# A change to a kernel

A Trainium2 kernel in Tile. Each change is traced through the code before it is run; then its result is given, and at the end why.

## The inputs

From the reference program:

~~~python
D_MODEL = 1024
BATCH = 1
SEQ = 512
DEPTH = 1
CONV_WIDTH = 512
CONV_K = 31
HGRN_HEADS = 4
HGRN_DK = 128
HGRN_DV = 128
HGRN_KW = HGRN_HEADS * HGRN_DK
HGRN_VW = HGRN_HEADS * HGRN_DV
CHUNK = 64
MEM_LEN = 256
XA_HEADS = 4
XA_HEAD_DIM = D_MODEL // XA_HEADS
N_GROUPS = 4
EXPERTS_PER_GROUP = 8
N_EXPERTS = N_GROUPS * EXPERTS_PER_GROUP
TOP_K = 2
D_FF = 512
EPS = 1e-6
ROUTER_BIAS_SCALE = 0.01
_COLS = (CONV_WIDTH, CONV_WIDTH, HGRN_KW, HGRN_KW, HGRN_VW, HGRN_VW, D_MODEL, D_MODEL)
IN_COLS = sum(_COLS)
SPLITS = [sum(_COLS[:i]) for i in range(1, len(_COLS))]
kernel_name = 'hybrid_conv_hgrn2_xattn_hmoe_layer'
_drawn_inputs = setup_inputs
def setup_inputs(seed: int = 0) -> dict:
    key = jax.random.key(seed)
    ks = iter(jax.random.split(key, 32))
    def nrm(shape, fan_in):
        return jax.random.normal(next(ks), shape, jnp.float32) * (fan_in ** -0.5)
    def gain(shape):
        return 1.0 + 0.02 * jax.random.normal(next(ks), shape, jnp.float32)
    def small(shape, scale):
        return scale * jax.random.normal(next(ks), shape, jnp.float32)
    L = DEPTH
    return {
        'x': jax.random.normal(next(ks), (BATCH, SEQ, D_MODEL), jnp.float32),
        'mem': jax.random.normal(next(ks), (BATCH, MEM_LEN, D_MODEL), jnp.float32),
        'norm_mix_g': gain((L, D_MODEL)),
        'w_in': nrm((L, D_MODEL, IN_COLS), D_MODEL),
        'conv_w': nrm((L, CONV_K, CONV_WIDTH), CONV_K),
        'conv_b': small((L, CONV_WIDTH), 0.02),
        'conv_ln_g': gain((L, CONV_WIDTH)),
        'conv_ln_b': small((L, CONV_WIDTH), 0.02),
        'conv_w_out': nrm((L, CONV_WIDTH, D_MODEL), CONV_WIDTH),
        'hgrn_lb_logits': small((L + 1, HGRN_KW), 0.5),
        'hgrn_onorm_g': gain((L, HGRN_DV)),
        'hgrn_w_out': nrm((L, HGRN_VW, D_MODEL), HGRN_VW),
        'w_mix_out': nrm((L, D_MODEL, D_MODEL), D_MODEL),
        'norm_xa_g': gain((L, D_MODEL)),
        'norm_mem_g': gain((L, D_MODEL)),
        'xa_w_q': nrm((L, D_MODEL, D_MODEL), D_MODEL),
        'xa_w_k': nrm((L, D_MODEL, D_MODEL), D_MODEL),
        'xa_w_v': nrm((L, D_MODEL, D_MODEL), D_MODEL),
        'xa_w_o': nrm((L, D_MODEL, D_MODEL), D_MODEL),
        'norm_ffn_g': gain((L, D_MODEL)),
        'router_group_w': nrm((L, D_MODEL, N_GROUPS), D_MODEL),
        'router_group_b': small((L, N_GROUPS), ROUTER_BIAS_SCALE),
        'router_expert_w': nrm((L, D_MODEL, N_EXPERTS), D_MODEL),
        'router_expert_b': small((L, N_EXPERTS), ROUTER_BIAS_SCALE),
        'moe_w_gate': nrm((L, N_EXPERTS, D_MODEL, D_FF), D_MODEL),
        'moe_w_up': nrm((L, N_EXPERTS, D_MODEL, D_FF), D_MODEL),
        'moe_w_down': nrm((L, N_EXPERTS, D_FF, D_MODEL), D_FF),
        'final_norm_g': gain((D_MODEL,)),
    }
def setup_inputs(seed=0):
    import zlib
    import numpy as np
    out = dict(_drawn_inputs(seed))
    spreads = {}
    factors = {'norm_mix_g': 3.029,
     'conv_b': 2.827,
     'conv_ln_g': 12.345,
     'conv_ln_b': 14.28,
     'hgrn_onorm_g': 5.244,
     'norm_xa_g': 8.0,
     'norm_mem_g': 4.897,
     'router_group_b': 44.264,
     'router_expert_b': 38.504,
     'final_norm_g': 9.73,
     'norm_ffn_g': 8.0}
    for name, (base, spread) in spreads.items():
        noise = np.random.default_rng([zlib.crc32(name.encode()), seed]).standard_normal(out[name].shape)
        drawn = base * np.exp(spread * noise) if base else spread * noise
        out[name] = jnp.asarray(drawn.astype(out[name].dtype))
    for name, factor in factors.items():
        out[name] = (out[name] * factor).astype(out[name].dtype)
    return out
~~~

## The kernel

This version passes the check below. Parts that the changes do not touch are left out, as marked.

~~~python
from contextlib import ExitStack
import numpy as np
import concourse.bacc as bacc
import concourse.bass as bass
import concourse.tile as tile
from concourse import bass_utils, mybir
from concourse._compat import with_exitstack
from concourse.bass import ds
F32 = mybir.dt.float32
F32R = mybir.dt.float32r
BF16 = mybir.dt.bfloat16
I32 = mybir.dt.int32
U8 = mybir.dt.uint8
AF = mybir.ActivationFunctionType
OP = mybir.AluOpType
AX = mybir.AxisListType
PSUM = bass.MemoryType.PSUM
SP, ACT, DVE = mybir.EngineType.SP, mybir.EngineType.Activation, mybir.EngineType.DVE
# ... lines 19 to 21 left out
D = 1024
NB = 4
# ... lines 24 to 27 left out
NE = 32
FF = 512
LEVELS = (64, 32, 16, 8, 4, 2, 1)
NST = 4
# ... lines 32 to 53 left out
def pe_cost(out, kw):
    n = free_size(out)
    if kw.get("lhsT") is not None and kw["lhsT"].dtype == F32R:
        return 0.42 * n if n >= 256 else 213
    return 1.68 * n if kw.get("lhsT") is not None else 110
@with_exitstack
def tile_layer(ctx, tc, x, mem, norm_mix_g, w_in, conv_w, conv_b, conv_ln_g, conv_ln_b, conv_w_out,
# ... lines 61 to 67 left out
    V, S, G, PE = meters
# ... lines 69 to 76 left out
    const = ctx.enter_context(tc.tile_pool(name="const", bufs=1))
    keep = ctx.enter_context(tc.tile_pool(name="keep", bufs=1))
    pool = ctx.enter_context(tc.tile_pool(name="pool", bufs=3))
    psum = ctx.enter_context(tc.tile_pool(name="psum", bufs=8, space=PSUM))
    ctx.enter_context(tc.manual_schedule())
    def unit(name, dt=F32):
        return pool.tile([128, 2048], dt, name=name, tag="u", bufs=16)
    def side(name):
        return pool.tile([128, 1024], F32, name=name, tag="x", bufs=2)
    def q4(name, dt=F32, tag="o"):
        return pool.tile([128, 1024], dt, name=name, tag=tag, bufs=4 if tag == "o" else 3)
# ... lines 88 to 90 left out
    def plan_t(w, c0, ncols, nk):
        for c in range(c0, c0 + ncols, 256):
            for k in range(0, nk, 4):
                plan.append((w, k, 4, c, 256))
    def plan_n(w, c0, ncols):
        for c in range(c0, c0 + ncols, 512):
            for k in range(0, 8, 2):
                plan.append((w, k, 2, c, 512))
    raws, splits, used = [], [], [0]
    RAW, SPL, WIDE = 4, 3, 16
    extra = []
    def push_raw():
        i = len(raws)
        w, k, nk, c, n = plan[i]
        if i < WIDE:
            if i % 2 == 0:
                raws.append(unit("raw2"))
            else:
                raws.append(raws[i - 1])
# ... lines 110 to 115 left out
        raw = pool.tile([128, 1024], F32, name="raw", tag="raw", bufs=2)
        nc.sync.dma_start(out=raw.rearrange("p (k c) -> p k c", k=nk),
                          in_=w[k * 128:(k + nk) * 128, c:c + n].rearrange("(k p) c -> p k c", p=128))
        raws.append(raw)
    def push_split(lo_eng=None):
# ... lines 121 to 124 left out
        hi, lo = q4("wh", F32R, "wh"), q4("wl", F32R, "wl")
        raw = raws[i][:, i % 2 * 1024:][:, :1024] if i < WIDE else raws[i]
        S.copy(out=hi, in_=raw)
        (lo_eng or (V if i < WIDE and i % 2 else G)).tensor_tensor(out=lo, in0=raw, in1=hi.bitcast(F32), op=OP.subtract)
        splits.append(tuple(t.rearrange("p (k c) -> p k c", k=nk) for t in (hi, lo)))
# ... lines 130 to 153 left out
    def step(t):
        try:
            t[1] = next(t[0]) or 0
# ... lines 157 to 160 left out
    def drain(t=None):
        while threads if t is None else t in threads:
            step(t or threads[0])
    def start_thread(gen):
        t = [gen, 0]
        threads.append(t)
# ... lines 167 to 173 left out
        PE.matmul(ps, lhsT=a[0], rhs=b[0], start=start, stop=False)
        PE.matmul(ps, lhsT=a[0], rhs=b[1], start=False, stop=False)
        PE.matmul(ps, lhsT=a[1], rhs=b[0], start=False, stop=stop)
    def gemm_t(ncols, nk, act, n, evac, parts=1, mid=None):
        for c in range(0, ncols, 256):
            pss = [bank("pt") for _ in range(2)]
            ws = []
            for kh in range(nk // 4):
                ws.append(chunk(SPL if parts == 1 else 2))
# ... lines 183 to 205 left out
    def gemm_n(act, blocks, evac, stagger=False, mid=None, after={}):
        pss = [bank("pn") for _ in range(blocks)]
# ... lines 208 to 212 left out
        for j in range(2 if stagger else 4):
            w = chunk()
            for b in range(blocks):
# ... lines 216 to 221 left out
        if stagger:
            ws = [chunk(2), chunk(2)]
            for b in range(blocks):
                for j in range(2):
                    part(2 + j, ws[j], b)
                    if j == 0 and b == blocks - 1:
# ... lines 228 to 231 left out
                if b == blocks - 1:
# ... lines 233 to 248 left out
    xs = keep.tile([128, NB, D], F32, name="xs")
    memx = unit("memx").rearrange("p (b d) -> p b d", b=2)
# ... lines 251 to 254 left out
    for _ in range(2):
        push_raw()
    gmix = q4("gmix")
    extra.append(lambda: nc.sync.dma_start(out=gmix, in_=norm_mix_g.to_broadcast([128, D])))
    for b in range(NB):
        extra.append(lambda b=b: nc.sync.dma_start(out=xs[:, b, :], in_=x[b * 128:(b + 1) * 128, :]))
    extra.append(lambda: done.add("x"))
# ... lines 262 to 268 left out
    tmp = unit("tmp")
# ... lines 270 to 272 left out
    G.memset(tmp[:, 128:384], 0.0)
    ident = const.tile([128, 128], F32, name="ident")
    G.affine_select(ident, ones, pattern=[[1, 128]], compare_op=OP.is_equal, fill=0.0, base=0,
                    channel_multiplier=-1)
    identr = const.tile([128, 128], F32R, name="identr")
    V.tensor_copy(out=identr, in_=ident)
    onesr = const.tile([128, 128], F32R, name="onesr")
    V.tensor_copy(out=onesr, in_=ones)
    st = const.tile([128, 96], F32, name="st")
    def rsqrt_steps(v, y, t):
        V.tensor_scalar(y.bitcast(I32), v.bitcast(I32), 1, None, op0=OP.arith_shift_right)
# ... lines 284 to 286 left out
        for _ in range(3):
# ... lines 288 to 293 left out
    def rsqrt(ssq, y, t, n):
        V.tensor_scalar(ssq, ssq, 1.0 / n, EPS, op0=OP.mult, op1=OP.add)
        for _ in rsqrt_steps(ssq, y, t):
            pass
    def rsqrt_col(v, y, t, p):
        V.tensor_scalar(y.bitcast(I32), v.bitcast(I32), 1, None, op0=OP.arith_shift_right)
# ... lines 300 to 302 left out
        V.scalar_tensor_tensor(t, y, v, y, op0=OP.mult, op1=OP.mult)
# ... lines 304 to 306 left out
        V.tensor_tensor(out=y, in0=y, in1=t, op=OP.mult)
        yield
        V.scalar_tensor_tensor(t, y, v, y, op0=OP.mult, op1=OP.mult)
# ... lines 310 to 312 left out
        V.tensor_scalar(p, p, t, 1.875, op0=OP.mult, op1=OP.add)
        yield
        V.tensor_tensor(out=y, in0=y, in1=p, op=OP.mult)
        yield
    def act_pair(name, dt=F32R):
        hi = [unit(name + "h", dt) for _ in range(2)]
        lo = [unit(name + "l", dt) for _ in range(2)]
# ... lines 320 to 324 left out
        ps = bank("px")
# ... lines 326 to 328 left out
        S.copy(out=dst_h, in_=pv)
        V.tensor_tensor(out=dst_l, in0=pv, in1=dst_h.bitcast(F32), op=OP.subtract)
    memT = [unit("memT", F32R).rearrange("p (k t) -> p k t", k=8) for _ in range(2)]
    gmem = tmp[:, 1152:1160]
    pg = bank("pg")
    PE.transpose(pg[:, :8], grow[:8, :128], ident[:8, :8])
    V.tensor_copy(out=gmem, in_=pg[:, :8])
    sq = [q4("sq") for _ in range(2)]
    for b in range(2):
        S.activation(sq[b], memx[:, b, :], AF.Square, accum_out=st[:, 64 + b:65 + b])
    for k in range(8):
# ... lines 340 to 342 left out
        S.activation(memT[0][:, k, :], pk, AF.Copy, scale=gmem[:, k:k + 1])
# ... lines 344 to 347 left out
    rsqrt(st[:, 64:66], st[:, 66:68], st[:, 68:70], D)
    diag, rmem = (tmp[:, c:c + 256] for c in (1280, 1536))
    for b in range(2):
        V.tensor_scalar(diag[:, b * 128:(b + 1) * 128], ident, st[:, 66 + b:67 + b], None, op0=OP.mult)
# ... lines 352 to 354 left out
    for name, ap, n in (("cb", conv_b[0], 4), ("lng", conv_ln_g[0], 4), ("lnb", conv_ln_b[0], 4),
                        ("lb0", hgrn_lb_logits[0], 4), ("lb1", hgrn_lb_logits[1], 4), ("on", hgrn_onorm_g[0], 1),
                        ("ffn", norm_ffn_g[0], 8)):
        small.append((rows[at:at + n, :], ap.rearrange("(r p) -> r p", p=128)))
        vec_at[name] = at
        at += n
    small.append((trows[:TAPS * 4, :], conv_w.rearrange("t (c p) -> (t c) p", p=128)))
    extra.append(lambda: [nc.sync.dma_start(out=a, in_=b) for a, b in small])
# ... lines 363 to 386 left out
    PCo = const.tile([128, 4, 64], F32, name="PCo")
    tli = const.tile([1, 2 * NTL + 1], I32, name="tli")
    def prepare():
        yield from until("x")
        yield 20000
        for b in range(NB):
            sq = q4("sq")
            S.activation(sq, xs[:, b, :], AF.Square, accum_out=st[:, b:b + 1])
        rsqrt(st[:, 0:4], st[:, 4:8], st[:, 8:12], D)
        yield now() + 2500
        for b in range(NB):
            t = q4("xn")
            V.scalar_tensor_tensor(t, xs[:, b, :], st[:, 4 + b:5 + b], gmix, op0=OP.mult, op1=OP.mult)
            yield now()
            for k2 in range(2):
                sl = slice(b * 128, (b + 1) * 128)
                transposed(t, k2 * 4, hT[0][k2][:, :, sl], hT[1][k2][:, :, sl])
# ... lines 404 to 407 left out
        V.tensor_copy(out=vecs, in_=pv[:, :32])
        V.tensor_scalar(taps, pv[:, 128:128 + TAPS * 4], 0.5, None, op0=OP.mult)
        lbe = tmp[:, 384:400]
        V.tensor_tensor(out=lbe[:, 8:12], in0=vec("lb0", 0, 4), in1=vec("lb1", 0, 4), op=OP.max)
        V.tensor_tensor(out=lbe[:, 0:4], in0=vec("lb0", 0, 4), in1=lbe[:, 8:12], op=OP.subtract)
        V.tensor_tensor(out=lbe[:, 4:8], in0=vec("lb1", 0, 4), in1=lbe[:, 8:12], op=OP.subtract)
        S.activation(lbe[:, 0:8], lbe[:, 0:8], AF.Exp)
        V.tensor_tensor(out=lbe[:, 12:16], in0=lbe[:, 0:4], in1=lbe[:, 4:8], op=OP.add)
# ... lines 416 to 423 left out
        G.iota(prow, pattern=[[1, 128]], base=0, channel_multiplier=0)
        G.iota(pcol, pattern=[[0, 128]], base=0, channel_multiplier=1)
        xr = tmp[:, 768:896].bitcast(I32)
        V.tensor_tensor(out=xr, in0=pcol, in1=prow, op=OP.bitwise_xor)
        V.tensor_tensor(out=trib, in0=prow, in1=pcol, op=OP.is_ge)
        caus, half = tmp[:, 896:1024], tmp[:, 1024:1152]
        V.tensor_tensor(out=caus, in0=prow, in1=pcol, op=OP.is_gt)
        yield
        for li, m in enumerate(LEVELS):
            V.scalar_tensor_tensor(half, xr, float(m), caus, op0=OP.is_ge, op1=OP.mult)
            V.scalar_tensor_tensor(masks[:, li, :], xr, float(2 * m), half, op0=OP.is_lt, op1=OP.mult)
        V.tensor_copy(out=masks[:, 7, :], in_=ident)
        V.memset(reset, 1.0)
        for b in range(NB):
# ... lines 438 to 445 left out
        G.iota(it1, pattern=[[1, 128]], base=1, channel_multiplier=0, allow_small_or_imprecise_dtypes=True)
        G.iota(dn, pattern=[[-1, 4]], base=4, channel_multiplier=0, allow_small_or_imprecise_dtypes=True)
        V.tensor_scalar(dn, dn, BIG, None, op0=OP.mult)
        G.iota(e_row, pattern=[[1, 32]], base=0, channel_multiplier=0, allow_small_or_imprecise_dtypes=True)
        G.iota(e_col, pattern=[[0, 1]], base=0, channel_multiplier=1)
        V.tensor_scalar(base, e_row[:64], -1.0, 32.0, op0=OP.mult, op1=OP.add)
        for e in range(NST):
            V.memset(base[:, e:e + 1], 1e6 * (NST - e))
        V.tensor_scalar(kc[:, 6:7].bitcast(I32), e_col[:64], 31, None, op0=OP.bitwise_and)
        V.tensor_copy(out=kc[:, 0:1], in_=kc[:, 6:7].bitcast(I32))
        V.tensor_scalar(kc[:, 2:3], kc[:, 0:1], -1.0, 32.0, op0=OP.mult, op1=OP.add)
        V.tensor_scalar(kc[:, 3:4], kc[:, 0:1], -1e6, 1e6 * NST, op0=OP.mult, op1=OP.add)
        V.tensor_tensor(out=kc[:, 2:3], in0=kc[:, 2:3], in1=kc[:, 3:4], op=OP.max)
        V.memset(R2, 0.0)
        V.tensor_tensor(out=wr, in0=wr, in1=vec("ffn", 0, 8)[:, :, None].to_broadcast([128, 8, 36]), op=OP.mult)
    keyT = unit("keyT").rearrange("p (k t) -> p k t", k=8)
    valN = unit("valN").rearrange("p (b d) -> p b d", b=2)
    start_thread(prepare())
    first_key = []
    def ev_key(i, ps):
        if i == 0:
            first_key.append(ps)
# ... lines 468 to 473 left out
        V.tensor_tensor(out=keyT[:, i, :], in0=ps, in1=rmem, op=OP.mult)
    def ev_val(b, ps):
        S.activation(valN[:, b, c * 512:(c + 1) * 512], ps, AF.Copy, scale=st[:, 66 + b:67 + b])
# ... lines 477 to 480 left out
    def u4(name, dt=F32):
        return unit(name, dt).rearrange("p (c t) -> p c t", c=4)
    Vn2 = [side("Vn").rearrange("p (b v) -> p b v", b=2) for _ in range(2)]
    Vn = [Vn2[b // 2][:, b % 2, :] for b in range(NB)]
    gemm_n(act_h, NB, lambda b, ps: S.copy(out=Vn[b], in_=ps))
    cum, kT, qT = u4("cum"), u4("kT"), u4("qT")
    def ev_f(i, ps):
        S.activation(cum[:, i, :], ps, AF.Tanh, scale=0.5)
# ... lines 489 to 491 left out
    def ev_silu2(dst, name):
        def ev(i, ps):
            S.activation(dst[:, i, :], ps, AF.Tanh, scale=0.5)
# ... lines 495 to 500 left out
    def hgrn_state():
# ... lines 502 to 504 left out
        ssq, y, t = st[:, 16:32], st[:, 32:48], st[:, 48:64]
        sq = q4("sq")
        for b in range(NB):
            po = bank("po")
            for h in range(NH):
                sl = slice(h * 128, (h + 1) * 128)
                PE.matmul(po[:, sl], lhsT=ST[:, b, sl], rhs=Vn[b][:, sl], start=True, stop=b == 0)
                if b:
                    PE.matmul(po[:, sl], lhsT=qe[:, h, b * 128:(b + 1) * 128], rhs=hs[:, h, :],
                              start=False, stop=True)
            if b < NB - 1:
# ... lines 516 to 522 left out
                for h in range(NH):
                    sl = slice(h * 128, (h + 1) * 128)
                    PE.matmul(pst[:, sl], lhsT=kn[:, sl], rhs=Vn[b][:, sl], start=True, stop=True)
# ... lines 526 to 533 left out
            for h in range(NH):
                S.activation(sq[:, :128], oN[:, b, h * 128:(h + 1) * 128], AF.Square,
                             accum_out=ssq[:, b * 4 + h:b * 4 + h + 1])
            yield now()
        rsqrt(ssq, y, t, 4 * 128)
        V.tensor_scalar(y, y, 0.5, None, op0=OP.mult)
        for b in range(NB):
# ... lines 541 to 546 left out
        for h in range(NH):
            ps = bank("pot")
            for b in range(NB):
                PE.transpose(ps[:, b * 128:(b + 1) * 128], oN[:, b, h * 128:(h + 1) * 128], ident)
            V.scalar_tensor_tensor(gT[:, h, :], ps, vec("on", 0), gT[:, h, :], op0=OP.mult, op1=OP.mult)
            S.activation(ohl[0][:, h, :], gT[:, h, :], AF.Copy, scale=0.5)
# ... lines 553 to 555 left out
    def hgrn_scores():
# ... lines 557 to 563 left out
        G.memset(ST, 0.0)
        def scores(li, left, right, at):
            for b in range(NB):
# ... lines 567 to 584 left out
        for li, m in enumerate(LEVELS):
# ... lines 586 to 592 left out
            if prev is None:
# ... lines 594 to 609 left out
        V.tensor_tensor(out=kevb, in0=cvb[:, :, 127:128].to_broadcast([128, 16, 128]), in1=cvb, op=OP.subtract)
        S.activation(ke, ke, AF.Exp)
        yield from scores(6, prev, prev, at)
        V.tensor_copy(out=elast, in_=qe.rearrange("p c (n t) -> p (c n) t", t=128)[:, :, 127])
        V.tensor_tensor(out=qe, in0=qe, in1=qT, op=OP.mult)
        yield
        V.tensor_tensor(out=ke, in0=ke, in1=kT, op=OP.mult)
# ... lines 617 to 623 left out
        ps = bank(name)
# ... lines 625 to 628 left out
    def conv():
# ... lines 630 to 652 left out
        S.activation(mu, pmu, AF.Copy, scale=1.0 / CW)
        sq = u4("sq")
        for c in range(5):
            if c < 4:
                V.tensor_tensor(out=cv[:, c, :], in0=cv[:, c, :], in1=mu, op=OP.subtract)
                S.activation(sq[:, c, :], cv[:, c, :], AF.Square)
# ... lines 659 to 666 left out
        V.tensor_copy(out=v, in_=pvar)
        yield
        V.tensor_scalar(v, v, 1.0 / CW, EPS, op0=OP.mult, op1=OP.add)
        V.tensor_scalar(y.bitcast(I32), v.bitcast(I32), 1, None, op0=OP.arith_shift_right)
        V.tensor_scalar(y.bitcast(I32), y.bitcast(I32), -1.0, float(0x5F3759DF), op0=OP.mult, op1=OP.add)
        yield
        for _ in range(3):
# ... lines 674 to 690 left out
    for c in range(2):
        def ev_cg(i, ps):
            S.activation(uT[:, 2 * c + i, :], ps, AF.Tanh, scale=0.5)
# ... lines 694 to 704 left out
    def ev_gate(i, ps):
# ... lines 706 to 708 left out
        S.activation(gates[w][i // 4][:, i % 4, :], ps, AF.Tanh, scale=0.5)
# ... lines 710 to 713 left out
        V.scalar_tensor_tensor(t, t, 1.0, ps, op0=OP.add, op1=OP.mult)
# ... lines 715 to 717 left out
    def ev_conv(i, ps):
        t0, t1 = (gates[w][i // 4][:, i % 4, :] for w in range(2))
        V.scalar_tensor_tensor(t0, t0, 1.0, ps, op0=OP.add, op1=OP.mult)
        V.tensor_tensor(out=t0, in0=t0, in1=t1, op=OP.add)
        h, l = (mT[j][i // 4][:, i % 4, :] for j in range(2))
        S.copy(out=h, in_=t0)
        G.tensor_tensor(out=l, in0=t0, in1=h.bitcast(F32), op=OP.subtract)
# ... lines 725 to 727 left out
    h2T = [[unit("h2", F32R).rearrange("p (b k t) -> p b k t", b=4, k=4) for _ in range(2)] for _ in range(2)]
    def resid(b, c, ps, half, col):
        t = xs[:, b, c * 512:(c + 1) * 512]
        V.scalar_tensor_tensor(t, ps, half, t, op0=OP.mult, op1=OP.add)
        sq = q4("sq")
        S.activation(sq[:, :512], t, AF.Square, accum_out=st[:, col + 4 * c + b:col + 4 * c + b + 1])
    xg = [unit("xg").rearrange("p (b d) -> p b d", b=NB) for _ in range(2)]
    def gained(b, c, eng):
        eng.tensor_tensor(out=xg[c][:, b, :], in0=xs[:, b, c * 512:(c + 1) * 512], in1=gxa[:, c * 512:(c + 1) * 512],
# ... lines 737 to 739 left out
    def h2_first():
        for b in range(NB):
            gained(b, 0, G)
        yield now() + 5000
        for b in range(NB):
            h2_piece(b, 0)
            yield now()
    gemm_n(taker(mT), NB, lambda b, ps: resid(b, 0, ps, 0.5, 64))
# ... lines 748 to 754 left out
    def split_kv(h):
        t = unit("kv", F32R).rearrange("p (i two m) -> p i two m", i=4, two=2)
# ... lines 757 to 761 left out
    gemm_n(taker(mT), NB, ev_mix, stagger=True)
    drain()
    dump("x1", xs)
    rq, nrq = st[:, 80:84], st[:, 84:88]
    def rest_of_h2():
        h2_piece(3, 1)
        V.tensor_tensor(out=st[:, 64:68], in0=st[:, 64:68], in1=st[:, 68:72], op=OP.add)
        rsqrt(st[:, 64:68], rq, st[:, 72:76], D)
        V.tensor_scalar(nrq, rq, -1.0 / 16.0, None, op0=OP.mult)
        V.tensor_scalar(rq, rq, 1.0 / 16.0, None, op0=OP.mult)
    mx, sm = st[:, 0:16], st[:, 16:32]
# ... lines 773 to 776 left out
    def scores(h, q2):
        Ps = q4("P").rearrange("p (b m) -> p b m", b=4)
        for b2 in range(2):
# ... lines 780 to 789 left out
            for j in range(2):
                b = b2 * 2 + j
                S.activation(Ps[:, b, :], pv3[:, j, :], AF.Exp, scale=rq[:, b:b + 1],
                             bias=mx[:, a + j:a + j + 1], accum_out=sm[:, a + j:a + j + 1])
        V.reciprocal(sm[:, h * 4:h * 4 + 4], sm[:, h * 4:h * 4 + 4])
        V.tensor_tensor(out=Ps, in0=Ps,
                        in1=sm[:, h * 4:h * 4 + 4, None].to_broadcast([128, 4, 256]), op=OP.mult)
        return Ps
    def probs_t(h, Ps):
        PT[h] = unit("PT", F32R).rearrange("p (i c t) -> p i c t", i=2, c=2)
        for mc in range(2):
            ps = bank("ppt")
            for b in range(NB):
# ... lines 803 to 816 left out
    for h in range(NH):
        q2 = [q4("q2", F32R).rearrange("p (k t) -> p k t", k=2) for _ in range(2)]
# ... lines 819 to 831 left out
            pv_out(h - 1)
    eviews = [w.rearrange("e (p k) c -> e p (k c)", k=k) for w, k in ((moe_w_gate, 8), (moe_w_up, 8), (moe_w_down, 4))]
    heavy = [[(NE - 1 - i, 32), (NST + i, 96)] for i in range(HEAVY)]
    mids = [*range(2, NST), *range(NST + HEAVY, NST + HEAVY + MIDS)]
    light = list(range(NST + HEAVY + MIDS, NE - HEAVY))
    triple = [[(mids[i], 64), (light[2 * i], 32), (light[2 * i + 1], 32)] for i in range(len(light) // 2)]
    rest = [(o, 64) for o in mids[len(triple):]]
    rest = [rest[i:i + 2] for i in range(0, len(rest), 2)]
    t, h, r = (iter(v) for v in (triple, heavy, rest[::-1]))
    blocks = [[(0, 64), (1, 64)]] + [next({"t": t, "h": h, "r": r}[c]) for c in "thtrhtrhtrhrt"]
    assert sorted(o for blk in blocks for o, cap in blk) == list(range(NE))
    nblk = len(blocks)
    def segments(p):
        res, s0 = [], 0
        for j, (o, cap) in enumerate(blocks[p]):
            off = 0
            while off < cap:
                n = 32 if s0 % 64 or cap - off < 64 else 64
                res.append((s0, n, j, off))
                s0, off = s0 + n, off + n
        return res
    def slots(p):
        return sum(cap for o, cap in blocks[p])
    eidx = [None] * NE
    loaded = {}
    def load_unit(src, i, name):
        u = unit(name)
# ... lines 859 to 862 left out
    def load_halves(src, i, name):
        ts = []
        for h in range(2):
            tag = HALVES[nload[0]][h]
            ts.append(pool.tile([128, 1024], F32, name=name, tag=tag, bufs={"o": 4, "x": 2, "raw": 2}.get(tag, 3)))
# ... lines 868 to 873 left out
        return u.rearrange("p (k c) -> p k c", k=n)[:, kk, :]
    def expert_src(which, o):
        e = o if o < NST else eidx[o]
        v = eviews[which]
        return v[e] if isinstance(e, int) else v[ds(e, 1)].rearrange("e p c -> p (e c)")
    def loader():
        for p, blk in enumerate(blocks):
            for w in range(3):
                loaded[p, w] = [[] for _ in blk]
            order = [(w, i, j) for w in range(3) for i in range(2) for j in range(len(blk))]
            for w, i, j in sorted(order, key=lambda u: p == 1 and blk[u[2]][0] >= NST):
                o = blk[j][0]
                if o >= NST and eidx[o] is None:
                    eidx[o] = nc.values_load(ids[0:1, o:o + 1], engines=[SP], min_val=0, max_val=NE - 1)
                load = load_halves if nload[0] in HALVES else load_unit
# ... lines 889 to 906 stand in the diff
    plT, pl = bank("plT"), bank("pl")
    rtmp = q4("rtmp")
    rat = [0]
    def rt(*shape):
        n = int(np.prod(shape))
        a = rtmp[:, rat[0]:rat[0] + n]
# ... lines 913 to 919 left out
    def x2_t(b, half):
        ps = bank("px")
        for k in range(4):
            PE.transpose(ps[:, k * 128:(k + 1) * 128], xs[:, b, (half * 4 + k) * 128:(half * 4 + k + 1) * 128], ident)
        return ps
    def half0():
        for b in range(NB):
            ps = x2_t(b, 0)
            V.tensor_copy(out=hb0[:, :, b * 128:(b + 1) * 128], in_=ps.rearrange("p (k t) -> p k t", k=4))
            yield now()
        for k in range(4):
            PE.matmul(plT[:36, :], lhsT=wr[:, k, :], rhs=hb0[:, k, :], start=k == 0, stop=False, skip_group_check=True)
    def turned(b):
        ps = x2_t(b, 1)
        hb1[b] = q4("hb1")
        S.copy(out=hb1[b][:, 0:512], in_=ps)
    def logits(b):
        sl = slice(b * 128, (b + 1) * 128)
        for k in range(4):
            PE.matmul(plT[:36, sl], lhsT=wr[:, 4 + k, :], rhs=hb1[b][:, k * 128:(k + 1) * 128], start=False,
                      stop=k == 3, skip_group_check=True)
        S.copy(out=hb1[b][:36, 512:640], in_=plT[:36, sl])
    def logits_back(b):
        PE.transpose(pl[:, b * 36:(b + 1) * 36], hb1[b][:36, 512:640], ident[:36, :36])
    def factor(b):
        v, y, t, p = (st[:, c + b:c + b + 1] for c in (32, 36, 40, 44))
# ... lines 946 to 958 stand in the diff
    top, quota = rt(4, 8), rt(4)
    PC = rt(4, 64)
    def route(b):
        def col(t):
            return t[:, b:b + 1]
        v0, v1 = top[:, b, 0:1], top[:, b, 1:2]
        V.scalar_tensor_tensor(lg[:, b, :], pl[:, b * 36:(b + 1) * 36], st[:, 36 + b:37 + b], br,
                               op0=OP.mult, op1=OP.add)
        yield
        V.tensor_reduce(out=col(gm), in_=gl[:, b], axis=AX.X, op=OP.max)
# ... lines 969 to 971 left out
        V.tensor_reduce(out=col(kg), in_=gsel[:, b], axis=AX.X, op=OP.max)
# ... lines 973 to 977 left out
        V.max(out=top[:, b], in_=em[:, b])
        yield
        V.tensor_scalar(eq[:, b], em[:, b], v1, None, op0=OP.is_equal)
        V.tensor_scalar(col(quota), v1, v0, 1.0, op0=OP.is_equal, op1=OP.add)
# ... lines 982 to 988 left out
    def go_on(gens, n=99):
        for _ in range(n):
            for g in gens:
                next(g, None)
    def ev_o(b, ps):
        if b == 0:
            V.tensor_scalar(st[:, 32:36], st[:, 32:36], 1.0 / D, EPS, op0=OP.mult, op1=OP.add)
# ... lines 996 to 1004 left out
    def mid_o(b):
        if b == 0:
            drain()
        else:
            turned(b - 1)
# ... lines 1010 to 1018 stand in the diff
            PE.matmul(ppos[:, b * 32:(b + 1) * 32], lhsT=trib if b2 == b else onesb, rhs=Mb[:, b2, :],
                      start=b2 == 0, stop=b2 == b)
        yield
        V.tensor_tensor(out=PC[:, b, 0:32], in0=ppos[:, b * 32:(b + 1) * 32], in1=Mb[:, b], op=OP.mult)
        yield
    OHB = pool.tile([128, 1024], F32, name="OH", tag="raw", bufs=2).rearrange("p (i b s) -> p i b s", i=2, b=4)
    def one_hot(p, pc):
        OH = OHt[p] = OHB[:, p % 2]
        s0 = 0
        for o, n in blocks[p]:
            V.tensor_tensor(out=OH[:, :, s0:s0 + n], in0=it1[:, None, :n].to_broadcast([128, 4, n]),
                            in1=pc[:, :, o:o + 1].to_broadcast([128, 4, n]), op=OP.is_equal)
            s0 += n
        if s0 < 128:
            V.memset(OH[:, :, s0:], 0.0)
    def xt_rows(XT, ps, k):
        V.tensor_tensor(out=XT[:, k:k + 4, :], in0=ps.rearrange("p (k s) -> p k s", k=4),
                        in1=gfn[:, k:k + 4, None].to_broadcast([128, 4, 128]), op=OP.mult)
    def xt_tile():
        return side("XT").rearrange("p (k s) -> p k s", k=8)
    def gather(OH):
        XT = xt_tile()
        for k in range(8):
            if k % 4 == 0:
# ... lines 1043 to 1049 stand in the diff
        return XT
    OHt, XTt = {0: OHB[:, 0]}, {0: xt_tile()}
    g0 = [bank("pd") for _ in range(2)]
    def gather0(b):
        V.tensor_tensor(out=OHt[0][:, b].rearrange("p (j s) -> p j s", j=2),
                        in0=it1[:, None, :64].to_broadcast([128, 2, 64]),
# ... lines 1056 to 1062 stand in the diff
            if k == 3:
                yield
    def chain(b):
        yield from factor(b)
        yield from route(b)
        yield from positions(b)
        yield from gather0(b)
    ch = [chain(b) for b in range(NB)]
    start_thread(half0())
    gemm_n(taker(oT), NB, ev_o, stagger=True, mid=mid_o)
# ... lines 1073 to 1075 left out
    go_on(ch[1:3], 2)
    go_on(ch[0:1], 1)
    go_on(ch[1:2], 1)
    logits(3)
    go_on(ch[2:4], 2)
    go_on(ch[1:4], 2)
# ... lines 1082 to 1098 stand in the diff
            nc.sync.dma_start(out=out[b * 128:(b + 1) * 128, :], in_=xs[:, b, :])
        return
    for b in range(NB):
        PE.matmul(ppos[:, 128:160], lhsT=onesb, rhs=Mb[:, b, :], start=b == 0, stop=b == NB - 1)
    pcnt = bank("pcnt")
    for b in range(NB):
        for j in range(2):
            PE.matmul(pcnt[j * 32:(j + 1) * 32, :1], lhsT=Mb[:, b, :], rhs=onesb[:, :1], start=b == 0, stop=b == NB - 1)
    def order():
# ... lines 1108 to 1111 left out
        V.tensor_scalar(krk, krow, kc[:, 1:2], 0.0, op0=OP.is_gt, op1=OP.add, accum_out=kc[:, 4:5])
        for j in range(2):
            sl = slice(j * 32, (j + 1) * 32)
            V.tensor_scalar(R2[sl, sl], e_row[sl, :], kc[sl, 4:5], None, op0=OP.is_equal)
        V.tensor_copy(out=kc[:, 5:6], in_=pcnt[:64, :1])
    def combine_weights():
        ex, c0 = rt(4), rt(4)
        V.tensor_tensor(out=gex, in0=gl, in1=gm[:, :, None].to_broadcast([128, 4, 4]), op=OP.subtract)
        V.tensor_tensor(out=em, in0=em, in1=top[:, :, 0:1].to_broadcast([128, 4, 32]), op=OP.subtract)
        V.tensor_scalar(em, em, -1000.0, None, op0=OP.max)
        V.tensor_tensor(out=ex, in0=top[:, :, 1], in1=top[:, :, 0], op=OP.subtract)
# ... lines 1123 to 1125 left out
        V.tensor_reduce(out=gs, in_=gex, axis=AX.X, op=OP.add)
        V.scalar_tensor_tensor(c0, ex, 1.0, gs, op0=OP.add, op1=OP.mult)
        V.reciprocal(c0, c0)
        V.tensor_tensor(out=em, in0=em, in1=Mb, op=OP.mult)
        V.tensor_tensor(out=PC[:, :, 32:64], in0=em, in1=c0[:, :, None].to_broadcast([128, 4, 32]), op=OP.mult)
# ... lines 1131 to 1134 left out
        V.tensor_copy(out=ids, in_=pid[0:1, 0:32])
        return pid
    def ordered():
        pct = bank("pct")
        for b in range(NB):
            PE.transpose(pct[:64, b * 128:(b + 1) * 128], PC[:, b, :], ident)
        pcs = q4("pcs")
        S.copy(out=pcs[:64, :512], in_=pct[:64, :])
        ppc = bank("ppc")
        for b in range(NB):
            PE.matmul(ppc[:, b * 64:(b + 1) * 64], lhsT=pcs[:64, b * 128:(b + 1) * 128], rhs=R2, start=True, stop=True)
        V.tensor_copy(out=PCo, in_=ppc[:, :256].rearrange("p (b e) -> p b e", b=4))
    def past_caps(pid):
# ... lines 1148 to 1151 left out
        V.memset(capr[:, NST:NST + HEAVY], 96.0)
        V.memset(capr[:, NST + HEAVY + MIDS:], 32.0)
        V.tensor_tensor(out=crow, in0=pid[0:1, 32:64], in1=capr, op=OP.subtract)
        for i in range(4):
            V.tensor_scalar(nx[:, i, :], crow, float(128 * i), None, op0=OP.is_gt)
        V.tensor_tensor(out=nx[:, 0:2, :], in0=nx[:, 0:2, :], in1=nx[:, 2:4, :], op=OP.add)
        V.tensor_tensor(out=nex, in0=nx[:, 0, :], in1=nx[:, 1, :], op=OP.add)
# ... lines 1159 to 1161 left out
        jt, to, tb, tc_ = (tf[:, i * NTL:(i + 1) * NTL] for i in range(4))
        V.tensor_copy(out=jt, in_=e_row[0:1, :NTL])
        V.tensor_tensor(out=dv, in0=endx[:, None, :].to_broadcast([1, NTL, 32]),
                        in1=jt[:, :, None].to_broadcast([1, NTL, 32]), op=OP.is_le)
        V.tensor_reduce(out=to, in_=dv, axis=AX.X, op=OP.add)
        V.tensor_scalar(to, to, float(NE - 1), None, op0=OP.min)
        V.tensor_tensor(out=dv, in0=dv, in1=nex[:, None, :].to_broadcast([1, NTL, 32]), op=OP.mult)
        V.tensor_reduce(out=tb, in_=dv, axis=AX.X, op=OP.add)
        V.tensor_tensor(out=tb, in0=jt, in1=tb, op=OP.subtract)
        V.tensor_scalar(tb, tb, 128.0, None, op0=OP.mult)
        V.tensor_tensor(out=dv, in0=to[:, :, None].to_broadcast([1, NTL, 32]),
                        in1=e_row[0:1, None, :].to_broadcast([1, NTL, 32]), op=OP.is_equal)
        V.tensor_tensor(out=dv, in0=dv, in1=capr[:, None, :].to_broadcast([1, NTL, 32]), op=OP.mult)
        V.tensor_reduce(out=tc_, in_=dv, axis=AX.X, op=OP.add)
# ... lines 1176 to 1183 stand in the diff
            PE.transpose(ps[:, b * 128:(b + 1) * 128], OH[:, b, :], ident)
# ... lines 1185 to 1205 stand in the diff
        ps = bank("pg")
        for k in range(8):
            for s0, n, j, off in segments(p):
                w = rows_of(ws[j][k // 4], k % 4, 4)
                PE.matmul(ps[s0:s0 + n, :], lhsT=XT[:, k, s0:s0 + n], rhs=w, start=k == 0, stop=k == 7)
            if mid and k == 2:
                mid()
        return ps
    def hidden(sg, hd, n=128):
        ph = bank("ph")
        for k in range(4):
            PE.transpose(ph[:, k * n:(k + 1) * n], sg[:n, k::4], ident[:n, :n])
        S.copy(out=hd[:, :4 * n], in_=ph[:, :4 * n])
    def weighted(pys, wsl, n=128):
        yh, yl = q4("yh", F32R, "wh"), q4("yl", F32R, "wl")
        for hf in range(2):
            sl = slice(hf * 512, (hf + 1) * 512)
            S.activation(yh[:n, sl], pys[hf][:n], AF.Copy, scale=wsl[:n])
            V.scalar_tensor_tensor(yl[:n, sl], pys[hf][:n], wsl[:n], yh[:n, sl].bitcast(F32),
                                   op0=OP.mult, op1=OP.subtract)
        return yh[:n], yl[:n]
    def down(p, hd):
        nw = slots(p)
        ws = loaded[p, 2]
        pys = [bank("py") for _ in range(2)]
        segs = segments(p)
        order = [(k, hf, sg) for k in range(4) for hf in range(2) for sg in segs]
        if p == nblk - 1:
            order = [u for sg in segs for u in order if u[0] < 2 and u[2] == sg] + \
                [u for u in order if u[0] > 1 and u[2] == segs[0]] + [u for u in order if u[0] > 1 and u[2] != segs[0]]
        for k, hf, (s0, n, j, off) in order:
            w = rows_of(ws[j][k // 2], k % 2, 2)[:, hf * 512:(hf + 1) * 512]
            PE.matmul(pys[hf][s0:s0 + n, :], lhsT=hd[:, k * nw + s0:k * nw + s0 + n], rhs=w, start=k == 0, stop=k == 3)
        return weighted(pys, WS[p], nw)
    def combine(oht, y, after=None):
        for b in range(NB):
            for hf in range(2):
                ps = bank("pc")
# ... lines 1244 to 1252 stand in the diff
    def past_block(j):
        oj = nc.values_load(tli[0:1, ds(j, 1)], engines=[SP, DVE], min_val=0, max_val=NE - 1)
        bj = nc.values_load(tli[0:1, ds(j + NTL, 1)], engines=[DVE], min_val=0, max_val=T)
# ... lines 1256 to 1264 stand in the diff
        XT = gather(OH)
# ... lines 1266 to 1274 stand in the diff
            for k in range(8):
                w = ws[which][k // 4].rearrange("p (k c) -> p k c", k=4)[:, k % 4, :]
                PE.matmul(ps, lhsT=XT[:, k, :], rhs=w, start=k == 0, stop=k == 7)
# ... lines 1278 to 1285 stand in the diff
            ps = bank("py")
            for k in range(4):
                w = ws[2][k // 2].rearrange("p (k c) -> p k c", k=2)[:, k % 2, hf * 512:(hf + 1) * 512]
                PE.matmul(ps, lhsT=hd[:, k * 128:(k + 1) * 128], rhs=w, start=k == 0, stop=k == 3)
            pys.append(ps)
        combine(oht, weighted(pys, wsl[:, 0:1]))
    def gain_rows(row):
        gfin = q4("gfin")
        for hf in range(2):
            ps = bank("pgf")
            PE.matmul(ps, lhsT=ident[0:1, 0:1].to_broadcast([1, 128]), rhs=row[:, hf * 512:(hf + 1) * 512],
                      start=True, stop=True)
            S.copy(out=gfin[:, hf * 512:(hf + 1) * 512], in_=ps)
# ... lines 1299 to 1306 stand in the diff
        if p == nblk - 1:
# ... lines 1308 to 1341 stand in the diff
    def norm2(b):
        v, t1, y, t = (st[:, c + b:c + b + 2] for c in (0, 4, 8, 12))
        V.scalar_tensor_tensor(v, t1, 1.0, v, op0=OP.mult, op1=OP.add)
        yield
        V.tensor_scalar(v, v, 1.0 / D, EPS, op0=OP.mult, op1=OP.add)
        yield
        yield from rsqrt_steps(v, y, t)
    fin = [norm2(0), norm2(2)]
# ... lines 1350 to 1356 stand in the diff
            S.activation(rb, rb, AF.Copy, scale=a)
        nc.sync.dma_start(out=out[b * 128:(b + 1) * 128, :], in_=rb)
# ... lines 1359 to 1367 stand in the diff
    go_on(fin[0:1], 5)
    go_on(fin, 12)
    store(0)
    store(1)
    go_on(fin)
    store(2)
# ... lines 1374 to 1378 left out
def kernel(**inputs):
    nc = bacc.Bacc("TRN2", target_bir_lowering=False, num_devices=1)
    arrays, aps = {}, []
    for name in INPUTS:
        a = np.ascontiguousarray(inputs[name])
        arrays[f"in_{name}_dram"] = a
        aps.append(nc.dram_tensor(f"in_{name}_dram", a.shape, mybir.dt.from_np(a.dtype), kind="ExternalInput").ap())
# ... lines 1386 to 1390 left out
~~~

## The check

Each version is built for the chip and then run in the instruction-level simulator with its race detector on. The run must end, and the outputs must be finite and agree with the reference within bounds. A version can fail by a data race, a semaphore race, a deadlock, NaN or inf, wrong values, a read of memory that it has not written, or a refusal by the build. The simulator fills memory that was never written with NaN and refuses most reads of bytes that still belong to an earlier tile. Tile gives a tile its slot at its first write; tiles of one tag take their slots in the order in which the code first writes them, while other ready work may be reordered; a deadlock over slots is found when the kernel is built.

## Change 1, to the kernel above

~~~diff
--- before.py
+++ after.py
@@ -889,18 +889,14 @@
                 loaded[p, w][j].append(load(expert_src(w, o), i, "w" + "gud"[w]))
                 yield
     loads, nload, HALVES = loader(), [0], {
-        12: ("wh", "wl"), 15: ("wh", "wl"), 16: ("o", "x"), 17: ("o", "raw")}
+        14: ("wh", "wl"), 17: ("wh", "wl"), 18: ("o", "x"), 19: ("o", "raw")}
     def load_ahead(n):
         while nload[0] < min(n, 6 * NE):
             next(loads)
             nload[0] += 1
-    hn = [unit("hn").rearrange("p (b d) -> p b d", b=2) for _ in range(2)]
     hb0 = unit("hb").rearrange("p (k t) -> p k t", k=4)
-    for t in (*hn, hb0):
-        G.memset(t[:, 0, 0:1], 0.0)
-    def hblk(b):
-        return hn[b // 2][:, b % 2, :]
-    for i in range(2, 10, 2):
+    G.memset(hb0[:, 0, 0:1], 0.0)
+    for i in range(2, 12, 2):
         extra.append(lambda i=i: load_ahead(i))
     gemm_n(taker(oT), NB, lambda b, ps: resid(b, 0, ps, 1.0, 32),
            after={0: lambda: probs_t(3, Ps[3]), 1: lambda: pv_out(3)})
@@ -946,13 +942,6 @@
         V.scalar_tensor_tensor(v, y, 1.0 / D, v, op0=OP.mult, op1=OP.add)
         yield
         yield from rsqrt_col(v, y, t, p)
-    def normed(b, eng):
-        perm = xs[:, b, :].rearrange("p (q k) -> p k q", k=8)
-        h = hblk(b).rearrange("p (k q) -> p k q", k=8)
-        if eng is S:
-            S.activation(h, perm, AF.Copy, scale=st[:, 36 + b:37 + b])
-        else:
-            eng.tensor_scalar(h, perm, st[:, 36 + b:37 + b], None, op0=OP.mult)
     gl, el = lg[:, :, 0:4], lg[:, :, 4:36]
     gm, gs, gsel, gex, kg = rt(4), rt(4), rt(4, 4), rt(4, 4), rt(4)
     em, eq, rank = rt(4, 32), rt(4, 32), rt(4, 32)
@@ -1010,9 +999,6 @@
         if b > 1:
             logits_back(b - 2)
             go_on(ch[0:1] if b == 2 else ch[1:3], 6)
-        if b == 2:
-            normed(0, S)
-            normed(1, G)
     ppos = bank("ppos")
     def positions(b):
         for b2 in range(b + 1):
@@ -1043,7 +1029,7 @@
                 ps = bank("pd")
             sl = slice(k % 4 * 128, k % 4 * 128 + 128)
             for b in range(NB):
-                PE.matmul(ps[:, sl], lhsT=hblk(b)[:, k * 128:(k + 1) * 128], rhs=OH[:, b, :],
+                PE.matmul(ps[:, sl], lhsT=xs[:, b, k::8], rhs=OH[:, b, :],
                           start=b == 0, stop=b == NB - 1)
             if k % 4 == 3:
                 xt_rows(XT, ps, k - 3)
@@ -1056,7 +1042,7 @@
                         in1=PC[:, b, 0:2, None].to_broadcast([128, 2, 64]), op=OP.is_equal)
         yield
         for k in range(8):
-            PE.matmul(g0[k // 4][:, k % 4 * 128:k % 4 * 128 + 128], lhsT=hblk(b)[:, k * 128:(k + 1) * 128],
+            PE.matmul(g0[k // 4][:, k % 4 * 128:k % 4 * 128 + 128], lhsT=xs[:, b, k::8],
                       rhs=OHt[0][:, b, :], start=b == 0 and k % 4 == 0, stop=b == NB - 1, skip_group_check=True)
             if b == NB - 1 and k % 4 == 3:
                 xt_rows(XTt[0], g0[k // 4], k - 3)
@@ -1082,17 +1068,15 @@
     logits_back(3)
     go_on(ch[0:4], 1)
     go_on(ch[2:4], 4)
-    normed(2, S)
     go_on(ch[2:4], 1)
     go_on(ch[2:3], 1)
     go_on(ch[1:2])
-    normed(3, S)
     go_on(ch[3:4], 3)
     go_on(ch[2:4], 2)
     go_on(ch[2:3], 1)
     go_on(ch[3:4], 6)
     go_on(ch[2:4])
-    load_ahead(18)
+    load_ahead(20)
     dump("x2", xs)
     if upto < 2:
         for b in range(NB):
@@ -1176,8 +1160,11 @@
         V.tensor_tensor(out=tb, in0=tb, in1=tc_, op=OP.add)
         V.tensor_copy(out=tli[:, 0:2 * NTL], in_=tf[:, NTL:3 * NTL])
         V.tensor_copy(out=tli[:, 2 * NTL:], in_=endx[:, NE - 1:NE])
-    acc = xs
-    Y, OHT, WS = {}, {}, {}
+    accs = [unit("acc").rearrange("p (b d) -> p b d", b=2) for _ in range(2)]
+    begun = []
+    Y, OHT, WS, RS = {}, {}, {}, {}
+    def acc(b):
+        return accs[b // 2][:, b % 2, :]
     def turned_oh(OH):
         ps = bank("pst")
         for b in range(NB):
@@ -1185,21 +1172,25 @@
         oht = q4("oht", F32R)[:, :512]
         S.copy(out=oht, in_=ps)
         return oht
-    def sides(p):
+    def slot_cols(p, n):
         OH = OHt[p]
-        OHT[p] = turned_oh(OH)
-        n = len(blocks[p])
         wc = pool.tile([128, 16], F32, name="wc", tag="wc", bufs=2).rearrange("p (b j) -> p b j", b=4)
-        for j, (o, cap) in enumerate(blocks[p]):
+        for j in range(n):
+            o = blocks[p][j][0]
             V.tensor_copy(out=wc[:, :, j:j + 1], in_=PCo[:, :, 32 + o:33 + o])
+        V.tensor_copy(out=wc[:, :, n:n + 1], in_=st[:, 36:40, None])
         pw = bank("pw")
         for s0 in range(0, slots(p), 64):
             for b in range(NB):
-                PE.matmul(pw[s0:s0 + 64, 0:n], lhsT=OH[:, b, s0:s0 + 64], rhs=wc[:, b, 0:n], start=b == 0, stop=b == NB - 1)
+                PE.matmul(pw[s0:s0 + 64, 0:n + 1], lhsT=OH[:, b, s0:s0 + 64], rhs=wc[:, b, 0:n + 1],
+                          start=b == 0, stop=b == NB - 1)
         wsl = pool.tile([128, 8], F32, name="wsl", tag="wsl", bufs=6)
-        for s0, n, j, off in segments(p):
-            V.tensor_copy(out=wsl[s0:s0 + n, 0:1], in_=pw[s0:s0 + n, j:j + 1])
-        WS[p] = wsl[:, 0:1]
+        V.tensor_copy(out=wsl[:, 1:2], in_=pw[:, n:n + 1])
+        RS[p] = wsl[:, 1:2]
+        if n:
+            for s0, m, j, off in segments(p):
+                V.tensor_copy(out=wsl[s0:s0 + m, 0:1], in_=pw[s0:s0 + m, j:j + 1])
+            WS[p] = wsl[:, 0:1]
     def proj(p, which, mid=None):
         ws = loaded[p, which]
         XT = XTt[p]
@@ -1244,9 +1235,10 @@
                 sl = slice(hf * 512, (hf + 1) * 512)
                 for i in range(2):
                     PE.matmul(ps, lhsT=oht[:y[i].shape[0], b * 128:(b + 1) * 128], rhs=y[i][:, sl], start=i == 0, stop=i == 1)
-                V.tensor_tensor(out=acc[:, b, sl], in0=ps, in1=acc[:, b, sl], op=OP.add)
+                V.tensor_tensor(out=acc(b)[:, sl], in0=ps, in1=acc(b)[:, sl] if begun else xs[:, b, sl], op=OP.add)
                 if after:
                     after(b, hf)
+        begun.append(1)
     def past(ntile):
         with tc.For_i(0, ntile, 1) as j:
             past_block(j)
@@ -1256,9 +1248,11 @@
         ej = nc.values_load(ids[0:1, ds(oj, 1)], engines=[SP], min_val=0, max_val=NE - 1)
         it6 = q4("it6", tag="wh")
         G.iota(it6[:, :640], pattern=[[1, 640]], base=1, channel_multiplier=0, allow_small_or_imprecise_dtypes=True)
-        pj = pool.tile([128, 8], F32, name="pj", tag="wsl", bufs=6)
+        pj = pool.tile([128, 16], F32, name="pj", tag="wc", bufs=2)
+        pjw = pj[:, 4:12].rearrange("p (b j) -> p b j", j=2)
         V.tensor_copy(out=pj[:, 0:4, None], in_=PCo[:, :, ds(oj, 1)])
-        V.tensor_copy(out=pj[:, 4:8, None], in_=PCo[:, :, ds(oj + 32, 1)])
+        V.tensor_copy(out=pjw[:, :, 0:1], in_=PCo[:, :, ds(oj + 32, 1)])
+        V.tensor_copy(out=pjw[:, :, 1:2], in_=st[:, 36:40, None])
         OH = pool.tile([128, 1024], F32, name="OH", tag="raw", bufs=2)[:, :512].rearrange("p (b s) -> p b s", b=4)
         V.tensor_tensor(out=OH, in0=it6[:, ds(bj, 128)][:, None, :].to_broadcast([128, 4, 128]),
                         in1=pj[:, 0:4, None].to_broadcast([128, 4, 128]), op=OP.is_equal)
@@ -1266,9 +1260,9 @@
         oht = turned_oh(OH)
         pw = bank("pw")
         for b in range(NB):
-            PE.matmul(pw[:, :1], lhsT=OH[:, b, :], rhs=pj[:, 4 + b:5 + b], start=b == 0, stop=b == NB - 1)
+            PE.matmul(pw[:, :2], lhsT=OH[:, b, :], rhs=pjw[:, b, :], start=b == 0, stop=b == NB - 1)
         wsl = pool.tile([128, 8], F32, name="wsl", tag="wsl", bufs=6)
-        V.tensor_copy(out=wsl[:, 0:1], in_=pw[:, :1])
+        V.tensor_copy(out=wsl[:, 0:2], in_=pw[:, :2])
         ws = [[load_unit(v[ds(ej, 1)].rearrange("e p c -> p (e c)"), i, "w") for i in range(2)] for v in eviews]
         def proj1(which):
             ps = bank("pg")
@@ -1278,8 +1272,8 @@
             return ps
         t = q4("sghd")
         sg, hd = t[:, :512], t[:, 512:]
-        S.activation(sg, proj1(0), AF.Silu)
-        V.tensor_tensor(out=sg, in0=proj1(1), in1=sg, op=OP.mult)
+        S.activation(sg, proj1(0), AF.Silu, scale=wsl[:, 1:2])
+        V.scalar_tensor_tensor(sg, proj1(1), wsl[:, 1:2], sg, op0=OP.mult, op1=OP.mult)
         hidden(sg, hd)
         pys = []
         for hf in range(2):
@@ -1299,8 +1293,9 @@
         return gfin
     def known():
         counts.append(ordered_ids())
+        slot_cols(0, 0)
         combine_weights()
-        load_ahead(36)
+        load_ahead(28)
     counts = []
     order()
     for p in range(nblk):
@@ -1308,34 +1303,41 @@
             grow = q4("grow", tag="wl")[0:1, :]
             nc.scalar.dma_start(out=grow, in_=final_norm_g[None, :])
             ntile = nc.values_load(tli[0:1, 2 * NTL:2 * NTL + 1], min_val=0, max_val=NTL)
-        load_ahead(6 * sum(len(blk) for blk in blocks[:p + 1]) + 16 if p else 18)
+        if p > 1:
+            load_ahead(6 * sum(len(blk) for blk in blocks[:p + 1]) + 16)
         if p and p + 1 < nblk:
             one_hot(p + 1, PCo)
         t = q4("sghd")
         sg, hd = t[:, :512], t[:, 512:]
         n = slots(p)
-        S.activation(sg[:n], proj(p, 0, None if p else known)[:n], AF.Silu)
+        pg = proj(p, 0, None if p else known)
+        S.activation(sg[:n], pg[:n], AF.Silu, scale=RS[p][:n])
         if p:
             combine(OHT[p - 1], Y[p - 1])
+        if p == 1:
+            load_ahead(46)
         if p == nblk - 1:
-            sides(p)
+            OHT[p] = turned_oh(OHt[p])
             gfin = gain_rows(grow)
         pu = proj(p, 1)
-        V.tensor_tensor(out=sg[:n], in0=pu[:n], in1=sg[:n], op=OP.mult)
+        V.scalar_tensor_tensor(sg[:n], pu[:n], RS[p][:n], sg[:n], op0=OP.mult, op1=OP.mult)
         if p:
             if p + 1 < nblk:
                 XTt[p + 1] = gather(OHt[p + 1])
+                slot_cols(p + 1, len(blocks[p + 1]))
             hidden(sg, hd, n)
             if p < nblk - 1:
-                sides(p)
+                OHT[p] = turned_oh(OHt[p])
             Y[p] = down(p, hd)
         else:
             ordered()
             hidden(sg, hd, n)
             one_hot(p + 1, PCo)
-            sides(p)
+            OHT[p] = turned_oh(OHt[p])
+            slot_cols(p, len(blocks[p]))
             Y[p] = down(p, hd)
             XTt[p + 1] = gather(OHt[p + 1])
+            slot_cols(p + 1, len(blocks[p + 1]))
             past_caps(counts[0])
     past(ntile)
     res = [unit("res").rearrange("p (b d) -> p b d", b=2) for _ in range(2)]
@@ -1350,7 +1352,7 @@
     def store(b):
         rb, a = res[b // 2][:, b % 2, :], st[:, 8 + b:9 + b]
         if b == 3:
-            V.scalar_tensor_tensor(rb, acc[:, b, :], a, gfin, op0=OP.mult, op1=OP.mult)
+            V.scalar_tensor_tensor(rb, acc(b), a, gfin, op0=OP.mult, op1=OP.mult)
         elif b == 1:
             V.tensor_scalar(rb, rb, a, None, op0=OP.mult)
         else:
@@ -1359,9 +1361,9 @@
     def last(b, hf):
         sl = slice(hf * 512, (hf + 1) * 512)
         t = q4("sq", tag="wl")
-        S.activation(t[:, :512], acc[:, b, sl], AF.Square, accum_out=st[:, 4 * hf + b:4 * hf + b + 1])
+        S.activation(t[:, :512], acc(b)[:, sl], AF.Square, accum_out=st[:, 4 * hf + b:4 * hf + b + 1])
         if b < 3:
-            G.tensor_tensor(out=res[b // 2][:, b % 2, sl], in0=acc[:, b, sl], in1=gfin[:, sl], op=OP.mult)
+            G.tensor_tensor(out=res[b // 2][:, b % 2, sl], in0=acc(b)[:, sl], in1=gfin[:, sl], op=OP.mult)
         if b * 2 + hf >= 5:
             go_on(fin[0:1], 2 if b == 2 else 1)
     combine(OHT[nblk - 1], Y[nblk - 1], last)
~~~

### Trace

1. Hunks in order.
 - `HALVES` keys move from 12, 15, 16, 17 to 14, 17, 18, 19 (tags wh, wl, o, x, raw).
 - The two `hn` units (tag u) and `hblk` go; only `hb0` is memset; early loads run to 10 instead of 8.
 - `normed` and its four calls go.
 - `gather` and `gather0` take `xs[:, b, k::8]` as lhsT.
 - `load_ahead(18)` becomes 20.
 - `acc = xs` becomes two `acc` units (tag u), with `begun` and `RS`.
 - `sides` splits into `turned_oh` and `slot_cols` (tags wc, wsl, bank `pw`, an extra column from `st[:, 36:40]`).
 - `combine` reads `xs` the first time, `acc(b)` afterwards.
 - `past_block` makes `pj` 16 wide under tag wc, and `pw`, `wsl` two columns.
 - `known` adds `slot_cols(0, 0)` and loads to 28.
 - The main loop scales Silu and the up product by `RS[p]`, and loads to 46 after the combine at p = 1.
 - `store` and `last` read `acc(b)`.

2. Is the gathered column the same? The removed `normed` viewed `xs` as `p (q k) -> p k q` with k=8, so entry (k, q) was column 8q+k. `xs[:, b, k::8]` gives columns k, k+8, ..., k+1016, which is 128 columns. It is SBUF fp32, stepping along the free dimension only, which the Trainium skill (SBUF) allows for an operand. The column sets agree.

3. Does the algebra hold without the row factor? Both projections are linear in XT, so the factor can multiply their results. A slot of `OH` selects one token, so OHᵀ·`st[:, 36:40]` is that token's factor. The diff has `S.activation(sg[:n], pg[:n], AF.Silu, scale=RS[p][:n])` and `V.scalar_tensor_tensor(sg[:n], pu[:n], RS[p][:n], ...)`. An empty slot gets 0 in both, so its hidden row is 0. Both instructions have one PSUM tensor input and a [n,1] scalar, so they are legal for the engines.

4. Is `st[:, 36:40]` intact until the loop ends? `factor` writes y at 36+b. `norm2` uses st at 0 to 15, and `last` uses 4*hf+b. Printed code after routing leaves 36 to 39 alone.

5. Does `xs` keep its raw value for every gather? `combine` now writes `acc(b)[:, sl]` and reads `xs` only while `begun` is empty, that is during the first call, at p = 1. `begun.append(1)` follows its loops, so all eight halves of both `acc` units are written before any read of them. Closed.

6. Can tag u deadlock? Loads 0..19 less 14, 17, 18, 19 are 16 units, filling the 16 slots; the old version had 14 units plus two `hn`. Block 0 uses loads 0..11, all read by the end of `down(0)`. Loads to 28 add eight units (20..27) that fill slots freed by block 0. At the first `combine` the live units are 12, 13, 15, 16, 20..27, which is 12, so two `acc` make 14. `load_ahead(46)` comes after it in code, so loads 28 and 29, needed by `down(1)`, find space, and `proj(1, 0)` frees 12, 13, 20, 21. No cycle.

7. The half loads: block 1 sorts expert 2 first, so 12..17 are its six loads and 18..21 are gates of the two others. Load 14 holds wh and wl until `proj(1, 1)`, load 17 until `down(1)`; with three slots, `yh`/`yl` of block 0 take the third and `combine` frees it before `down(1)`. Loads 18 and 19 hold two o, one x, one raw until `proj(1, 0)`. XT of block 1 follows the last read of XT of block 0. The o tag has `rtmp`, `sghd` and these two; `pcs` follows the transposes of PC out of `rtmp`, a pressure of four tiles as before. Closed as far as the printed lines go.

8. `slot_cols` widths: n is at most 3, so the extra column is index 3 in a wc of four per b. For `slot_cols(0, 0)` the column is 0, and `slots(0)` is 128: the loop runs s0 = 0 and 64, so `pw[0:128, 0:1]` is written before the copy. For p = 0 every access is backed.

9. Does every block have 128 slots? The constants HEAVY and MIDS are left out, but the assert fixes the count. The string "thtrhtrhtrhrt" has five t, four h, four r. Block 0 uses 2 experts, t uses 15, h uses 8, so r must use 32−25 = 7. `rest = [rest[i:i + 2] ...]` on seven entries gives pairs and one last single, and `rest[::-1]` delivers that single first. The first r is letter 4, so `blocks[4]` holds one expert of cap 64 and `slots(4)` is 64. `one_hot` agrees that such a block exists: `if s0 < 128: V.memset(OH[:, :, s0:], 0.0)`.

10. Run `slot_cols(4, 1)`, called in iteration p = 3. `for s0 in range(0, slots(p), 64)` is range(0, 64, 64): only s0 = 0. The matmuls write `pw[0:64, 0:2]`. Then `V.tensor_copy(out=wsl[:, 1:2], in_=pw[:, n:n+1])` reads `pw[0:128, 1:2]`. Who writes partitions 64..127 of column 1 in this tile? No printed line: the matmul output names 64 partitions only, and the trn2 page on PSUM says inactive partitions keep their data, at most within a written 32-partition quadrant; 64..127 are other quadrants. The body of `bank` is left out, but a tile gets its slot at its first write, here these matmuls. The bytes are therefore an earlier bank tile's data or never written.

11. Does the old code avoid this? It copied only `pw[s0:s0 + n, j:j + 1]` per segment, and the new loop for `wsl[:, 0:1]` still does. Only the new full-height copy overreaches. The upper rows are not used later (`RS[p][:n]` with n = 64), so values would not suffer; the read itself is the violation. Correct rows 0..63 do not excuse it.

12. Remaining places. `past_block` matmuls write `pw[:, :2]` at all 128 rows, so its copy is covered. `pj` columns 0:4 and 4:12 are written before use, and wc has two buffers. `store` and `last` read finished `acc` halves. The wsl tag holds at most three live tiles of six.

13. Weighing: slots, tags, scaling and the move to `acc` close. The read of `pw[64:128]` for block 4 lies on an unconditional path and occurs on every schedule. The forecast is a refused read of memory not written under this tile, when the slot columns of the 64-slot block are copied.

Verdict before the run: it reads memory that it has not written, or goes out of bounds (chance of passing: 5 in 100).

### Result

The version read memory that it had not written, or went out of bounds.

~~~text
RuntimeError: Attempt to read data for sbuf tensor ids_178 (id: 42) accessed memory that's uninitialized
~~~

## Trying a fix

The message says that `ids_178`, the tile `ids` in SBUF, was read uninitialized. `loader` reads it through `values_load(ids[0:1, o:o + 1])` for every expert at or above `NST` = 4. Block 0 yields loads 0 to 11; the sort of block 1 puts the six loads of expert 2 next, 12 to 17. Load 18 is the first that needs `ids`, which `ordered_ids` writes only inside `known`. The change's `load_ahead(20)` pulls loads 18 and 19 before that. The repair must stop this call at 18; `load_ahead(28)` in `known`, after the write, then issues both with unchanged `HALVES`. Step 10 names a second unbacked read, `pw[64:128]` for the 64-slot block; its copy must cover `slots(p)` rows only.

~~~diff
--- before.py
+++ after.py
@@ -1077,5 +1077,5 @@
     go_on(ch[3:4], 6)
     go_on(ch[2:4])
-    load_ahead(20)
+    load_ahead(18)
     dump("x2", xs)
     if upto < 2:
@@ -1186,5 +1186,5 @@
                           start=b == 0, stop=b == NB - 1)
         wsl = pool.tile([128, 8], F32, name="wsl", tag="wsl", bufs=6)
-        V.tensor_copy(out=wsl[:, 1:2], in_=pw[:, n:n + 1])
+        V.tensor_copy(out=wsl[:slots(p), 1:2], in_=pw[:slots(p), n:n + 1])
         RS[p] = wsl[:, 1:2]
         if n:
~~~

Every read of `ids` now follows its write, and the copy reads only rows that the matmuls wrote. Loads 0 to 17 without 14 and 17 still fill 16 units. Loads 18 and 19 take two o slots, one x and one raw beside `rtmp`, `XT` and `OHB`; `sghd` takes the fourth o slot, and `pcs` waits for `rtmp`. The remaining risk is a slot cycle or bank pressure in left-out lines from `slot_cols(0, 0)` inside `proj`; it looks smaller than the chance of a clean run. Chance of passing: 80 in 100.

The patched version passed the check.

The run confirms that the patched version builds and stays within the check's bounds; it was not run on a chip. The patch cures the fault: loads 18 and 19 now follow the write of `ids`. It gives up their issue before the expert order is known, a part of the change. The `pw` hunk was not tested alone, so its need is not proven. The forecast's slot order rests in part on left-out lines.

## Why change 1 failed

The rule is in the code: a value must be written before the load that reads it, and a write that comes later in the code does not serve that load. The earlier `load_ahead(18)` stopped exactly before the first such load. A chip's output could be wrong (not run): `eidx` caches whatever the bytes held, so all six loads of each of the two light experts of block 1 could fetch a wrong expert's weights.

The trace in hindsight. The forecast was right, but by a wrong cause: step 10's `pw` read decided it, and no step asked who writes `ids` before load 18. Step 7 placed "18..21 are gates of the two others" correctly and never looked at the index they need.

Step 13 is false in "a refused read of memory not written under this tile, when the slot columns of the 64-slot block are copied": the message names `ids_178`, read earlier. Step 6 is false in "At the first `combine` the live units are 12, 13, 15, 16, 20..27, which is 12": `proj(1, 0)` precedes that call, leaving 15, 16, 22..27, which is 8.

No run reached the `pw` read of step 10: the first run stopped at `ids`, and the patched version copies only `:slots(p)` rows.

To carry over. When a prefetch count is raised, list each newly included load and check that the index or address register it needs has been computed before that point in the code.
